# A change to a kernel

A Trainium2 kernel in raw Bass. Each change is traced through the code before it is run; then its result is given, and at the end why.

## The inputs

From the reference program:

~~~python
D_MODEL = 1024
BATCH = 1
SEQ = 1024
DEPTH = 1
DEC_BATCH = 1
DEC_SEQ = 512
PAST_LEN = 128
MIX_WIDTH = D_MODEL
HY_WIDTH = MIX_WIDTH // 2
ML_WIDTH = MIX_WIDTH - HY_WIDTH
ML_HEADS = 4
ML_HEAD_DIM = ML_WIDTH // ML_HEADS
ML_CHUNK = 64
HY_ORDER = 2
HY_EMB = 33
HY_BANDS = (HY_EMB - 1) // 2
HY_FILTER_HIDDEN = 64
HY_DECAY_TARGET = 1e-2
HY_FAST_DECAY_PCT = 0.3
HY_SLOW_DECAY_PCT = 1.5
HY_MAX_DECAY = math.log(HY_DECAY_TARGET) / HY_FAST_DECAY_PCT
HY_MIN_DECAY = math.log(HY_DECAY_TARGET) / HY_SLOW_DECAY_PCT
D_FF = 2816
EPS = 1e-6
OFF_Q = 3 * HY_WIDTH
OFF_K = OFF_Q + ML_WIDTH
OFF_V = OFF_K + ML_WIDTH
OFF_O = OFF_V + ML_WIDTH
OFF_G = OFF_O + ML_WIDTH
N_GATE = 4 * ML_HEADS
P_IN = OFF_G + N_GATE
CONV_CH = OFF_V
kernel_name = "hyena_mlstm_parallel_encoder"
F32 = jnp.float32
_drawn_inputs = setup_inputs
def setup_inputs(seed: int = 0) -> dict:
    key = jax.random.key(seed)
    ks = jax.random.split(key, 28)
    nrm = lambda k, shape, scale: jax.random.normal(k, shape, F32) * scale
    is_f = jnp.array([0.0, 1.0, 0.0, 1.0], F32)[None, :, None]
    gate_b = jnp.where(is_f > 0,
                       3.0 + 3.0 * jax.random.uniform(ks[5], (DEPTH, 4, ML_HEADS), F32),
                       0.1 * jax.random.normal(ks[6], (DEPTH, 4, ML_HEADS), F32)).reshape(DEPTH, N_GATE)
    return {
        "x_prompt": nrm(ks[0], (BATCH, SEQ, D_MODEL), 1.0),
        "x_sample": nrm(ks[1], (DEC_BATCH, DEC_SEQ, D_MODEL), 1.0),
        "norm1_g": 1.0 + nrm(ks[2], (DEPTH, D_MODEL), 0.02),
        "w_in": nrm(ks[3], (DEPTH, D_MODEL, P_IN), D_MODEL ** -0.5),
        "conv_w": nrm(ks[4], (DEPTH, 3, CONV_CH), 3 ** -0.5),
        "conv_b": nrm(ks[7], (DEPTH, CONV_CH), 0.02),
        "gate_b": gate_b,
        "filt_w1": nrm(ks[8], (DEPTH, HY_EMB, HY_FILTER_HIDDEN), HY_EMB ** -0.5),
        "filt_b1": nrm(ks[9], (DEPTH, HY_FILTER_HIDDEN), 0.1),
        "filt_freq1": 1.0 + nrm(ks[10], (DEPTH, HY_FILTER_HIDDEN), 0.1),
        "filt_w2": nrm(ks[11], (DEPTH, HY_FILTER_HIDDEN, HY_FILTER_HIDDEN), HY_FILTER_HIDDEN ** -0.5),
        "filt_b2": nrm(ks[12], (DEPTH, HY_FILTER_HIDDEN), 0.1),
        "filt_freq2": 1.0 + nrm(ks[13], (DEPTH, HY_FILTER_HIDDEN), 0.1),
        "filt_w3": nrm(ks[14], (DEPTH, HY_FILTER_HIDDEN, 2 * HY_ORDER * HY_WIDTH), HY_FILTER_HIDDEN ** -0.5),
        "hy_bias": nrm(ks[15], (DEPTH, HY_ORDER, HY_WIDTH), 0.1),
        "ml_norm_g": 1.0 + nrm(ks[16], (DEPTH, ML_WIDTH), 0.02),
        "w_out": nrm(ks[17], (DEPTH, MIX_WIDTH, D_MODEL), MIX_WIDTH ** -0.5),
        "norm2_g": 1.0 + nrm(ks[18], (DEPTH, D_MODEL), 0.02),
        "w_up": nrm(ks[19], (DEPTH, D_MODEL, 2 * D_FF), D_MODEL ** -0.5),
        "ffn_conv_w": nrm(ks[20], (DEPTH, 3, 2 * D_FF), 3 ** -0.5),
        "ffn_conv_b": nrm(ks[21], (DEPTH, 2 * D_FF), 0.02),
        "w_down": nrm(ks[22], (DEPTH, D_FF, D_MODEL), D_FF ** -0.5),
        "final_g": 1.0 + nrm(ks[23], (D_MODEL,), 0.02),
    }
def setup_inputs(seed=0):
    import zlib
    import numpy as np
    out = dict(_drawn_inputs(seed))
    spreads = {}
    factors = {'ml_norm_g': 8.0, 'norm2_g': 4.641, 'ffn_conv_b': 4.463, 'final_g': 2.894}
    for name, (base, spread) in spreads.items():
        noise = np.random.default_rng([zlib.crc32(name.encode()), seed]).standard_normal(out[name].shape)
        drawn = base * np.exp(spread * noise) if base else spread * noise
        out[name] = __import__('jax').numpy.asarray(drawn.astype(out[name].dtype))
    for name, factor in factors.items():
        out[name] = (out[name] * factor).astype(out[name].dtype)
    return out
~~~

## The kernel

This version passes the check below. Parts that the changes do not touch are left out, as marked.

~~~python
import math
from contextlib import ExitStack
import numpy as np
import concourse.bass as bass
from concourse import mybir
from concourse.alu_op_type import AluOpType as ALU
F32, F32R = mybir.dt.float32, mybir.dt.float32r
ACT = mybir.ActivationFunctionType
P = 128
D = 1024
KD = D // P
SEQS = [(0, 1024), (1024, 512)]
T = sum(n for _, n in SEQS)
TT = T // P
CH = 512
NCH = T // CH
HY = 512
HEADS, HD = 4, 128
ORDER = 2
EMB, HID = 33, 64
FF = 2816
KF = FF // P
EPS = 1e-6
CLASSES = 4
N_QK, N_MIX, N_V, N_O = 2 * HEADS, 3 * HY // P, HEADS, HEADS
IN_KINDS = ["qk"] * N_QK + ["mix"] * N_MIX + ["v"] * N_V + ["o"] * N_O + ["gate"]
FIRST_MIX = N_QK
FIRST_V = FIRST_MIX + N_MIX
# ... lines 29 to 36 stand in the diff
        return [(kind_of(n - lag), kind_of(n - lag - 2)) for lag, _ in stages]
    def step(n0, n, i):
        for lag, body in stages:
            kind = kind_of(n - lag)
            if kind is not None:
# ... lines 42 to 48 stand in the diff
            run += 1
        if run >= 4:
            with eng.Fori(0, run // 2) as i:
                step(n, n, i)
                step(n, n + 1, i)
            n += run // 2 * 2
        else:
            step(n, n, None)
            n += 1
class Phase:
    lasting = None
    def __init__(self, nc, ctx, name):
        self.nc, self.ctx, self.name, self.sems = nc, ctx, name, []
        ctx.callback(self.clear)
    def sb(self, name, shape, dt=F32):
        return self.ctx.enter_context(self.nc.sbuf_tensor(f"{self.name}_{name}", shape, dt))
    def ps(self, name, shape, dt=F32):
        return self.ctx.enter_context(self.nc.psum_tensor(f"{self.name}_{name}", shape, dt))
    def sem(self, name):
        self.sems.append(self.ctx.enter_context(self.nc.semaphore(f"{self.name}_{name}")))
        return self.sems[-1]
    def pool_dma_sem(self, name):
        return Phase.lasting.enter_context(self.nc.semaphore(f"{self.name}_{name}"))
    def clear(self):
        if self.sems:
# ... lines 74 to 76 left out
            with self.nc.Block() as block:
                @block.sync
                def _(sp):
                    for start, end in zip(starts, ends):
                        sp.sem_clear(range(start, end))
def three_pass(pe, out, w_hi, w_lo, x_hi, x_lo, first, last):
    pe.matmul(out, w_hi, x_hi, start=first, stop=False)
    pe.matmul(out, w_hi, x_lo, start=False, stop=False)
    return pe.matmul(out, w_lo, x_hi, start=False, stop=last)
def norm_transpose(nc, name, g, ident, ht_hi, ht_lo, x_dram=None, x_sb=None):
    with ExitStack() as ctx:
        p = Phase(nc, ctx, name)
        x_in = [p.sb(f"x_in{b}", [P, D]) for b in range(2)] if x_sb is None else None
        gain = p.sb("gain", [P, D])
        junk = p.sb("junk", [P, D])
        sumsq, root, rstd = (p.sb(n, [P, TT]) for n in ("sumsq", "root", "rstd"))
        eps, eps_set = p.sb("eps", [P, 1]), p.sem("eps_set")
        xn = [p.sb(f"xn{b}", [P, D]) for b in range(2)]
        bank = [p.ps(f"bank{n}", [P, 4, P]) for n in range(4)]
        x_loaded = [p.sem(f"x_loaded{b}") for b in range(2)]
        gain_loaded = p.sem("gain_loaded")
        squared, root_ready, rstd_ready = p.sem("squared"), p.sem("root_ready"), p.sem("rstd_ready")
        xn_ready, transposed = p.sem("xn_ready"), p.sem("transposed")
        hi_ready, lo_ready = p.sem("hi_ready"), p.sem("lo_ready")
        kinds = ["tile"] * TT
        def x_of(k, b):
            return x_in[b][:, :] if x_sb is None else x_sb[:, bass.ds(k, 1), :].rearrange("p a d -> p (a d)")
        with nc.Block() as block:
            @block.sync
            def _(sp):
                sp.dma_start(gain[:, :], g.rearrange("(a d) -> a d", a=1).broadcast_to([P, D])).then_inc(gain_loaded, 16)
                def load(k, b, turn, kind, before):
                    if before:
                        sp.wait_ge(xn_ready, k - 1)
                    sp.dma_start(x_in[b][:, :], x_dram[bass.ds(k, 1), :, :].rearrange("a p d -> (a p) d")
                                 ).then_inc(x_loaded[b], 16)
                if x_sb is None:
                    pipelined(sp, kinds, [(0, load)])
            @block.scalar
            def _(act):
                act.wait_ge(eps_set, 1)
                def square(k, b, turn, kind, before):
                    if x_sb is None:
                        act.wait_ge(x_loaded[b], (turn + 1) * 16)
                    act.activation(junk[:, :], x_of(k, b), ACT.Square,
                                   accum_out=sumsq[:, bass.ds(k, 1)]).then_inc(squared, 1)
                    act.wait_ge(squared, k + 1)
                    act.activation(root[:, bass.ds(k, 1)], sumsq[:, bass.ds(k, 1)], ACT.Sqrt, bias=eps[:, :],
                                   scale=1.0 / D).then_inc(root_ready, 1)
                def high(k, b, turn, kind, before):
                    for h in range(2):
                        act.wait_ge(transposed, k * 2 + h + 1)
                        act.activation(ht_hi[:, 4 * h:4 * h + 4, bass.ds(k * P, P)], bank[2 * b + h][:, :, :],
                                       ACT.Copy).then_inc(hi_ready, 1)
                pipelined(act, kinds, [(0, square), (1, high)])
            @block.vector
            def _(dve):
                dve.memset(eps[:, :], EPS).then_inc(eps_set, 1)
                dve.wait_ge(gain_loaded, 16)
                def scale(k, b, turn, kind, before):
                    dve.wait_ge(root_ready, k + 1)
                    dve.reciprocal(rstd[:, bass.ds(k, 1)], root[:, bass.ds(k, 1)]).then_inc(rstd_ready, 1)
                    if before:
                        dve.wait_ge(transposed, k * 2 - 2)
                    dve.wait_ge(rstd_ready, k + 1)
                    dve.scalar_tensor_tensor(xn[b][:, :], x_of(k, b), rstd[:, bass.ds(k, 1)], gain[:, :],
                                             ALU.mult, ALU.mult).then_inc(xn_ready, 1)
                def low(k, b, turn, kind, before):
                    for h in range(2):
                        dve.wait_ge(hi_ready, k * 2 + h + 1)
                        dve.tensor_tensor(ht_lo[:, 4 * h:4 * h + 4, bass.ds(k * P, P)], bank[2 * b + h][:, :, :],
                                          ht_hi[:, 4 * h:4 * h + 4, bass.ds(k * P, P)].bitcast(F32),
                                          ALU.subtract).then_inc(lo_ready, 1)
                pipelined(dve, kinds, [(0, scale), (1, low)])
            @block.tensor
            def _(pe):
                def turn_tiles(k, b, turn, kind, before):
                    pe.wait_ge(xn_ready, k + 1)
                    for h in range(2):
                        if before:
                            pe.wait_ge(lo_ready, k * 2 + h - 3)
                        for q in range(4):
                            c = 4 * h + q
                            last = pe.transpose(bank[2 * b + h][:, q, :], xn[b][:, c * P:(c + 1) * P], ident[:, :])
                        last.then_inc(transposed, 1)
                pipelined(pe, kinds, [(0, turn_tiles)])
def split_weights(p, w_tiles, kinds, width=D):
# ... lines 164 to 168 left out
    for kt in range(KD):
# ... lines 170 to 180 left out
        last = dve.scalar_tensor_tensor(u[:, t0:t0 + n - 1], acc[:, t0 + 1:t0 + n], w_next, u[:, t0:t0 + n - 1],
                                        ALU.mult, ALU.add)
    last.then_inc(done, 1)
def input_projection(nc, w_tiles, conv_par, gate_bias, ident, ht_hi, ht_lo, qk_d, tok_d, o_d, gates_d):
    with ExitStack() as ctx:
# ... lines 186 to 191 left out
        acc = [p.ps(f"acc{b}", [P, T]) for b in range(2)]
# ... lines 193 to 195 left out
        stored = [p.pool_dma_sem(f"stored{b}") for b in range(2)]
        hi_ready, lo_ready, multiplied = p.sem("hi_ready"), p.sem("lo_ready"), p.sem("multiplied")
# ... lines 198 to 206 left out
        with nc.Block() as block:
            @block.sync
            def _(sp):
                sp.dma_start(cp[:, :, :], conv_par).then_inc(par_loaded, 16)
                sp.dma_start(gb[:, :], gate_bias).then_inc(par_loaded, 16)
                def load(k, b, turn, kind, before):
                    if before:
                        sp.wait_ge(lo_ready, k - 1)
                    sp.dma_start(raw[b][:, :, :], w_tiles[bass.ds(k, 1), :, :, :].rearrange("a p k c -> (a p) k c")
                                 ).then_inc(raw_loaded[b], 16)
                pipelined(sp, ["w"] * len(IN_KINDS), [(0, load)])
            @block.scalar
            def _(act):
# ... lines 220 to 238 left out
                def centre(k, b, turn, kind, before):
                    if kind in ("qk", "mix"):
                        act.wait_ge(multiplied, k + 1)
                        u_free(act, k, before)
                        act.activation(u[b][:, :], acc[b][:, :], ACT.Identity,
                                       bias=cp[:, bass.ds(k, 1), 3:4].rearrange("p a b -> p (a b)"),
                                       scale=cp[:, bass.ds(k, 1), 1:2].rearrange("p a b -> p (a b)")
# ... lines 246 to 248 left out
            def _(dve):
# ... lines 250 to 254 left out
                def gather(k, b, turn, kind, before):
# ... lines 256 to 261 left out
                    else:
                        dve.wait_ge(multiplied, k + 1)
                        u_free(dve, k, before)
                        if kind == "gate":
                            dve.tensor_scalar(u[b][:, :], acc[b][:, :], gb[:, :], None, ALU.add).then_inc(u_ready, 1)
                        else:
                            dve.tensor_copy(u[b][:, :], acc[b][:, :]).then_inc(u_ready, 1)
                pipelined(dve, IN_KINDS, [(0, low), (1, gather)])
            @block.tensor
            def _(pe):
                def product(k, b, turn, kind, before):
# ... lines 273 to 275 left out
                    channel_major_product(pe, acc[b], w_hi[b], w_lo[b], ht_hi, ht_lo).then_inc(multiplied, 1)
# ... lines 277 to 290 left out
            def _(pool):
                def store(k, b, turn, kind, before):
                    if kind in ("mix", "v"):
                        pool.wait_ge(t_copied, (k - FIRST_MIX) * 3 + 3)
                        pool.dma_start(tok_d[:, :, bass.ds((k - FIRST_MIX) * P, P)].rearrange("t p c -> p t c"),
                                       out[b][:, :, :]).then_inc(stored[b], 16)
                        return
                    first, dst = {"qk": (0, qk_d), "o": (FIRST_O, o_d), "gate": (FIRST_O + N_O, gates_d)}[kind]
                    pool.wait_ge(activated, k + 1 - (0 if kind == "qk" else FIRST_O - N_QK))
                    pool.dma_start(dst[bass.ds(k - first, 1), :, :].rearrange("a p t -> (a p) t"),
                                   out[b][:, :, :].rearrange("p a b -> p (a b)")).then_inc(stored[b], 16)
                pipelined(pool, IN_KINDS, [(0, store)])
                n = len(IN_KINDS)
                pool.wait_ge(stored[0], 16 * ((n + 1) // 2))
                pool.wait_ge(stored[1], 16 * (n // 2))
def gated_up_projection(nc, w_tiles, conv_par, ht_hi, ht_lo, g_d):
    kinds = ["ff"] * (2 * KF)
    with ExitStack() as ctx:
# ... lines 309 to 314 left out
        acc = [p.ps(f"acc{b}", [P, T]) for b in range(2)]
        par_loaded, stored = p.sem("par_loaded"), p.pool_dma_sem("stored")
        raw_loaded = [p.sem(f"raw_loaded{b}") for b in range(2)]
        hi_ready, lo_ready, multiplied = p.sem("hi_ready"), p.sem("lo_ready"), p.sem("multiplied")
        centred, half_step, u_ready = p.sem("centred"), p.sem("half_step"), p.sem("u_ready")
        gate_ready, gated = p.sem("gate_ready"), p.sem("gated")
        with nc.Block() as block:
            @block.sync
            def _(sp):
                sp.dma_start(cp[:, :, :], conv_par).then_inc(par_loaded, 16)
                def load(k, b, turn, kind, before):
                    if before:
                        sp.wait_ge(lo_ready, k - 1)
                    sp.dma_start(raw[b][:, :, :], w_tiles[bass.ds(k, 1), :, :, :].rearrange("a p k c -> (a p) k c")
                                 ).then_inc(raw_loaded[b], 16)
                pipelined(sp, kinds, [(0, load)])
            @block.scalar
            def _(act):
                act.wait_ge(par_loaded, 16)
                def high(k, b, turn, kind, before):
                    act.wait_ge(raw_loaded[b], (turn + 1) * 16)
                    if before:
                        act.wait_ge(multiplied, k - 1)
                    act.activation(w_hi[b][:, :, :], raw[b][:, :, :], ACT.Copy).then_inc(hi_ready, 1)
# ... lines 339 to 344 left out
                def centre(k, b, turn, kind, before):
                    act.wait_ge(multiplied, k + 1)
                    if before:
                        act.wait_ge(gated, turn)
                    act.activation(u[b][:, :], acc[b][:, :], ACT.Identity,
                                   bias=cp[:, bass.ds(k, 1), 3:4].rearrange("p a b -> p (a b)"),
                                   scale=cp[:, bass.ds(k, 1), 1:2].rearrange("p a b -> p (a b)")
                                   ).then_inc(centred, 1)
                pipelined(act, kinds, [(0, high), (2, silu), (1, centre)])
            @block.vector
            def _(dve):
                dve.wait_ge(par_loaded, 16)
                def low(k, b, turn, kind, before):
                    dve.wait_ge(hi_ready, k + 1)
                    dve.tensor_tensor(w_lo[b][:, :, :], raw[b][:, :, :], w_hi[b][:, :, :].bitcast(F32),
                                      ALU.subtract).then_inc(lo_ready, 1)
                def gate(k, b, turn, kind, before):
                    if b == 1:
                        dve.wait_ge(gate_ready, turn + 1)
                        if before:
                            dve.wait_ge(stored, turn * 16)
                        dve.tensor_tensor(prod[:, :], sg[:, :], u[0][:, :], ALU.mult).then_inc(gated, 1)
                def gather(k, b, turn, kind, before):
                    dve.wait_ge(centred, k + 1)
                    add_neighbours(dve, u[b], acc[b],
                                   cp[:, bass.ds(k, 1), 0:1].rearrange("p a b -> p (a b)"),
                                   cp[:, bass.ds(k, 1), 2:3].rearrange("p a b -> p (a b)"),
                                   half_step, u_ready, k)
                pipelined(dve, kinds, [(0, low), (2, gate), (1, gather)])
            @block.tensor
            def _(pe):
                def product(k, b, turn, kind, before):
                    pe.wait_ge(lo_ready, k + 1)
                    if before:
                        pe.wait_ge(u_ready, k - 1)
                    channel_major_product(pe, acc[b], w_hi[b], w_lo[b], ht_hi, ht_lo).then_inc(multiplied, 1)
                pipelined(pe, kinds, [(0, product)])
            @block.gpsimd
            def _(pool):
                with pool.Fori(0, KF) as i:
# ... lines 385 to 391 stand in the diff
        w_raw = [p.sb(f"w_raw{b}", [P, half]) for b in range(2)]
        w_hi, w_lo = (p.sb(n, [P, kt_count, half], F32R) for n in ("w_hi", "w_lo"))
# ... lines 394 to 459 stand in the diff
                    def product(k, b, turn, kind, before):
                        pe.wait_ge(s_lo_ready, k + 1 + h * TT)
# ... lines 462 to 519 stand in the diff
    m = np.arange(b)[:, None]
    fwd = np.zeros((CLASSES, P, 3, b // P, b // P, P), np.float32)
    inv = np.zeros((CLASSES, P, 3, b // P, b // P, P), np.float32)
    for c in range(CLASSES):
        k = c + 8 * np.arange(b)[None, :]
        phase = 2 * np.pi * ((m * (2 * k + 1)) % (4 * n)) / (4 * n)
        for j, a in enumerate((np.cos(phase), np.sin(phase), -np.sin(phase))):
            fwd[c, :, j] = a.reshape(b // P, P, b // P, P).transpose(1, 0, 2, 3)
            inv[c, :, j] = a.T.reshape(b // P, P, b // P, P).transpose(1, 0, 2, 3)
    return fwd, inv
def filter_tables():
    zs, ts = [], []
    for _, n in SEQS:
# ... lines 533 to 536 left out
        zs.append(np.concatenate([t, np.cos(ang), -np.sin(ang)], axis=-1).astype(np.float32))
        ts.append(-t[:, 0])
    lo, hi = math.log(1e-2) / 1.5, math.log(1e-2) / 0.3
    rates = np.abs(np.linspace(lo, hi, HY, dtype=np.float32))
    return (np.ascontiguousarray(np.concatenate(zs).T), np.ascontiguousarray(np.concatenate(ts).reshape(TT, P).T),
            np.ascontiguousarray(np.broadcast_to(rates, (P, HY))))
class Chain:
    def __init__(self, eng, sem):
        self.eng, self.sem, self.count = eng, sem, 0
    def __call__(self, ins):
        ins.then_inc(self.sem, 1)
        self.count += 1
        return self.count
    def need(self, count):
        self.eng.wait_ge(self.sem, count)
def radix_stage(dve, ch, x, cr, sn, tmp):
    r, t1, t2, u, v, pp, qq, ps_, qs = (tmp(j) for j in range(9))
    n_r = ch(dve.tensor_scalar(r, x(2), RH, None, ALU.mult))
# ... lines 555 to 569 left out
        last = dve.tensor_tensor(sn(c), a, r, sign)
    return last
def hyena_hidden(nc, par, w1, z_t, h2_d):
    magic, two_pi_hi, two_pi_lo = 1.5 * 2.0 ** 23, 6.28125, 2 * math.pi - 6.28125
    limit = 3.1415925
    with ExitStack() as ctx:
# ... lines 576 to 581 left out
        acc = p.ps("acc", [HID, T])
        loaded, multiplied, step, sined, stored = (p.sem(s) for s in ("loaded", "multiplied", "step", "sined", "stored"))
        with nc.Block() as block:
            @block.sync
            def _(sp):
                sp.dma_start(z[:, :], z_t).then_inc(loaded, 16)
                sp.dma_start(w1_sb[:, :], w1).then_inc(loaded, 16)
                sp.dma_start(w2_sb[:, :], par["filt_w2"]).then_inc(loaded, 16)
                sp.dma_start(bf[:, :], par["filt_bf"]).then_inc(loaded, 16)
                sp.wait_ge(sined, 2)
                sp.dma_start(h2_d, h[:, :]).then_inc(stored, 16)
                sp.wait_ge(stored, 16)
            @block.tensor
            def _(pe):
                pe.wait_ge(loaded, 64)
                for layer, (w, src) in enumerate(((w1_sb, z), (w2_sb, h))):
                    if layer:
                        pe.wait_ge(sined, 1)
                    for c in range(NCH):
                        last = pe.matmul(acc[:, c * CH:(c + 1) * CH], w[:, :], src[:, c * CH:(c + 1) * CH],
                                         start=True, stop=True)
                    last.then_inc(multiplied, 1)
            @block.vector
            def _(dve):
                ch = Chain(dve, step)
                dve.wait_ge(loaded, 64)
                for layer in range(2):
                    dve.wait_ge(multiplied, layer + 1)
# ... lines 610 to 619 left out
            def _(act):
                for layer in range(2):
                    act.wait_ge(step, 6 * (layer + 1))
                    if layer:
                        act.wait_ge(multiplied, 2)
                    act.activation(h[:, :], x[:, :], ACT.Sin).then_inc(sined, 1)
HC = HY // 2
def hyena_filters(nc, tables, neg_t, rates, par, h2_d, k_d, power_d):
# ... lines 628 to 633 left out
    with ExitStack() as ctx:
# ... lines 635 to 651 left out
        loaded, const_set = p.sem("loaded"), p.sem("const_set")
        tab_loaded = [p.sem(f"tab_loaded{s}") for s in range(len(SEQS))]
        taps_ready, decay_ready, decayed = p.sem("taps_ready"), p.sem("decay_ready"), p.sem("decayed")
        squared, combined, added, summed = p.sem("squared"), p.sem("combined"), p.sem("added"), p.sem("summed")
# ... lines 656 to 658 left out
        with nc.Block() as block:
# ... lines 660 to 680 left out
            def _(pe):
# ... lines 682 to 692 left out
                def transform(j):
                    g, ri, half = jobs[j]
# ... lines 695 to 729 left out
            def _(act):
                def decays(g):
                    s, _ = groups[g]
                    first = SEQS[s][0] // P
                    for tt in range(nts[s]):
# ... lines 735 to 737 left out
                        act.activation(decay[m % 2][:, :], rate[:, :], ACT.Exp,
                                       scale=nt_sb[:, first + tt:first + tt + 1]).then_inc(decay_ready, 1)
# ... lines 740 to 827 left out
    lag = 2
    classes = [(j, c) for j in range(len(jobs)) for c in range(CLASSES)]
    before = [sum(sns[jobs[j][0]] for j, _ in classes[:g]) for g in range(len(classes) + 1)]
# ... lines 831 to 837 left out
        power, bias = p.sb("power", [P, len(SEQS), ORDER, HY]), p.sb("bias", [P, ORDER, HY])
# ... lines 839 to 851 left out
        sem = {x: p.sem(x) for x in names}
# ... lines 853 to 962 left out
                        act.wait_ge(sem["stored"], 16 * (HC // P) * (j - last_jobs[0]))
# ... lines 964 to 974 left out
                            "p t q -> p (t q)")).then_inc(sem["stored"], 16)
# ... lines 976 to 986 left out
                act.wait_ge(sem["stored"], 16 * (HC // P) * len(last_jobs))
# ... lines 988 to 1077 left out
        act_step, transposed, copied, stored = p.sem("act_step"), p.sem("transposed"), p.sem("copied"), p.sem("stored")
# ... lines 1079 to 1085 left out
            def _(sp):
                sp.dma_start(gi[:, :], gates_d[0, 0:GATE_P, :]).then_inc(loaded, 16)
                sp.dma_start(gf[:, :], gates_d[0, GATE_P:P, :]).then_inc(loaded, 16)
                sp.wait_ge(top_ready, 1)
                sp.dma_start(neg_max_d, top[:, :]).then_inc(stored, 16)
                sp.wait_ge(stored, 16)
            @block.scalar
            def _(act):
                act.wait_ge(loaded, 32)
                act.activation(ab[:, :], gf[:, :], ACT.Abs).then_inc(act_step, 1)
                act.wait_ge(act_step, 1)
                act.activation(ab[:, :], ab[:, :], ACT.Exp, scale=-1.0).then_inc(act_step, 1)
                act.wait_ge(act_step, 2)
                act.activation(ab[:, :], ab[:, :], ACT.Ln, bias=1.0).then_inc(soft, 1)
                act.wait_ge(m_ready, 1)
                act.activation(fl[:, :], m[:, :], ACT.Exp, scale=-1.0).then_inc(floored, 1)
# ... lines 1102 to 1126 left out
            def _(pe):
                for j, src in enumerate((a, fl)):
                    pe.wait_ge((a_ready, floored)[j], 1)
                    for tt in range(TT):
                        last = pe.transpose(tbank[j][:, tt, :], src[:, tt * P:(tt + 1) * P], ident[0:GATE_P, 0:GATE_P])
                    last.then_inc(transposed, 1)
def mlstm_heads(nc, qk_d, tok_d, o_d, neg_max_d, masks, ml_gain, a_cols, floor_cols, ident, y_d):
    jobs = [(h, s) for h in range(HEADS) for s in range(len(SEQS))]
    kinds = [f"job {j}" for j in range(len(jobs))]
# ... lines 1136 to 1138 left out
    with ExitStack() as ctx:
# ... lines 1140 to 1152 left out
        eps = p.sb("eps", [P, 1])
        gm = p.sb("gain", [P, HEADS])
# ... lines 1155 to 1160 left out
        sem = {s: p.sem(s) for s in names}
# ... lines 1162 to 1168 left out
        with nc.Block() as block:
            @block.sync
            def _(sp):
                sp.dma_start(mask[:, :, :], masks).then_inc(sem["const_loaded"], 16)
                sp.dma_start(gm[:, :], ml_gain).then_inc(sem["const_loaded"], 16)
                for h in range(HEADS):
# ... lines 1175 to 1185 left out
                    for d in range(DIRS):
                        row = neg_max_d[32 * d + h:32 * d + h + 1, :]
# ... lines 1188 to 1196 left out
            def _(pool):
                for b in range(2):
                    pool.memset(v[b][:, :, HD:W], 1.0).then_inc(sem["ones_set"], 1)
                pool.memset(eps[:, :], EPS).then_inc(sem["const_set"], 1)
                pool.wait_ge(sem["const_loaded"], 32)
                for h in range(HEADS):
                    pool.wait_ge(sem["m_loaded"], 32 * (h + 1))
                    if h:
                        pool.wait_ge(sem["exp_ready"], tiles_before[2 * h])
                    for d in range(DIRS):
                        pool.tensor_tensor(diag[d][:, :, :], neg_m[d][:, :].rearrange("p (t q) -> p t q", q=P),
                                           mask[:, d:d + 1, :].broadcast_to([P, TT, P]),
                                           ALU.add).then_inc(sem["diag_ready"], 1)
            @block.tensor
            def _(pe):
# ... lines 1212 to 1225 left out
                def attend(j, jb, turn, kind, before):
                    h, s = jobs[j]
                    nt, first = nts[s], SEQS[s][0] // P
# ... lines 1229 to 1251 left out
            def _(act):
                act.wait_ge(sem["const_set"], 1)
                def weights(j, jb, turn, kind, before):
                    h, s = jobs[j]
                    nt, first = nts[s], SEQS[s][0] // P
                    act.wait_ge(sem["diag_ready"], 2 * (h + 1))
                    for st in range(nt):
# ... lines 1259 to 1261 left out
                        for d in range(DIRS):
                            bias = a_cols[:, first + st, 32 * d + h:32 * d + h + 1]
                            dst, tile = e[d][i % 2], first + st
# ... lines 1265 to 1270 left out
                def copy_heads(j, jb, turn, kind, before):
                    nt = nts[jobs[j][1]]
                    if j:
                        act.wait_ge(sem["squared"], j)
                    for tt in range(nt):
                        i = tiles_before[j] + tt
                        act.wait_ge(sem["attended"], i + 1)
                        act.activation(hs[:, tt, :, :].rearrange("p d w -> p (d w)"), hacc[i % 2][:, 0:DIRS * W],
                                       ACT.Copy).then_inc(sem["h_copied"], 1)
                    act.wait_ge(sem["h_copied"], tiles_before[j + 1])
                    act.activation(den[:, 0:nt, :], hs[:, 0:nt, :, HD], ACT.Abs).then_inc(sem["abs_ready"], 1)
                def root(j, jb, turn, kind, before):
                    nt = nts[jobs[j][1]]
                    act.wait_ge(sem["squared"], j + 1)
# ... lines 1285 to 1288 left out
            def _(dve):
                ch = Chain(dve, sem["step"])
                dve.wait_ge(sem["const_loaded"], 32)
                def weigh(j, jb, turn, kind, before):
# ... lines 1293 to 1296 left out
                    for st in range(nt):
# ... lines 1298 to 1300 left out
                        for d in range(DIRS):
                            lo, hi = (st, nt) if d == 0 else (0, st + 1)
                            at = place(d, nt, st, lo)
# ... lines 1304 to 1306 left out
                def normalise(j, jb, turn, kind, before):
                    h, s = jobs[j]
                    nt, first = nts[s], SEQS[s][0] // P
# ... lines 1310 to 1319 left out
                    dve.reduce_sum(ss[:, 0:nt], x2[:, 0:nt, :], axis=mybir.AxisListType.X).then_inc(sem["squared"], 1)
# ... lines 1321 to 1324 left out
                    dve.tensor_tensor(hn[:, 0:nt, :], x1[:, 0:nt, :],
                                      rs[:, 0:nt].unsqueeze(2).broadcast_to([P, nt, HD]), ALU.mult).then_inc(sem["normed"], 1)
                def scale(j, jb, turn, kind, before):
                    h, s = jobs[j]
                    t0, nt = SEQS[s][0], nts[s]
                    dve.wait_ge(sem["og_loaded"], 16 * (h + 1))
                    if h:
                        dve.wait_ge(sem["y_stored"], 16 * h)
                    for tt in range(nt):
                        i = tiles_before[j] + tt
                        dve.wait_ge(sem["transposed"], i + 1)
                        cols = slice(t0 + tt * P, t0 + (tt + 1) * P)
                        dve.scalar_tensor_tensor(y[:, cols], tbank[i % 2][:, 0:P], gm[:, h:h + 1], og[:, cols],
                                                 ALU.mult, ALU.mult).then_inc(sem["scaled"], 1)
                pipelined(dve, kinds, [(0, weigh), (2, scale), (1, normalise)])
WEIGHTS = ["w_in_t", "w_out_t", "w_up_t", "w_down_t"]
def encoder(nc, a, out_prompt, out_sample):
# ... lines 1342 to 1347 left out
    tok_d = scratch("tok_scratch", (TT, P, 4 * HY))
# ... lines 1349 to 1352 left out
    g_d = scratch("g_scratch", (KF, P, T))
    with ExitStack() as whole:
        Phase.lasting = whole
        w = Phase(nc, whole, "all")
        ident = w.sb("ident", [P, P])
        ident_loaded = w.sem("ident_loaded")
        with nc.Block() as block:
            @block.sync
            def _(sp):
                sp.dma_start(ident[:, :], a["identity"]).then_inc(ident_loaded, 16)
                sp.wait_ge(ident_loaded, 16)
# ... lines 1364 to 1366 left out
        with ExitStack() as ctx:
            p = Phase(nc, ctx, "h1")
            ht_hi, ht_lo = p.sb("hi", [P, KD, T], F32R), p.sb("lo", [P, KD, T], F32R)
            norm_transpose(nc, "n1", a["norm1_g"], ident, ht_hi, ht_lo, x_dram=a["x"])
            input_projection(nc, a["w_in_t"], a["conv_par"], a["gate_bias"], ident, ht_hi, ht_lo, qk_d, tok_d, o_d, gates_d)
        long_convolutions(nc, fwd, inv, k_d, power_d, a["hy_bias"], tok_d, ident, y_d)
        with ExitStack() as ctx:
            p = Phase(nc, ctx, "cols")
            a_cols, floor_cols = p.sb("a", [P, TT, GATE_P]), p.sb("floor", [P, TT, GATE_P])
            mlstm_gates(nc, gates_d, neg_max_d, a_cols, floor_cols, ident)
            mlstm_heads(nc, qk_d, tok_d, o_d, neg_max_d, a["masks"], a["ml_gain"], a_cols, floor_cols, ident, y_d)
        x_sb = w.sb("x", [P, TT, D])
        token_major_projection(nc, "out", KD, a["w_out_t"], y_d, x_sb, x_dram=a["x"])
        with ExitStack() as ctx:
            p = Phase(nc, ctx, "h2")
# ... lines 1382 to 1389 stand in the diff
    a["x"] = np.concatenate([get["x_prompt"].reshape(-1, D), get["x_sample"].reshape(-1, D)]).reshape(TT, P, D)
    w_in = get["w_in"][0]
    hy, ml = 3 * HY, HEADS * HD
    gate_cols = np.zeros((D, P), np.float32)
    for g, row in enumerate(GATE_ROWS):
        gate_cols[:, row:row + HEADS] = w_in[:, hy + 4 * ml + g * HEADS:hy + 4 * ml + (g + 1) * HEADS]
    w = np.concatenate([w_in[:, hy:hy + 2 * ml], w_in[:, :hy], w_in[:, hy + 2 * ml:hy + 4 * ml], gate_cols], axis=1)
    def column_tiles(m):
        return m.reshape(KD, P, -1, P).transpose(2, 1, 0, 3)
    a["w_in_t"] = column_tiles(w)
    par = np.concatenate([get["conv_w"][0], get["conv_b"]], axis=0)
    par = np.concatenate([par[:, hy:], par[:, :hy]], axis=1)
    a["conv_par"] = par.reshape(4, N_CONV, P).transpose(2, 1, 0)
    bias = np.zeros((P, 1), np.float32)
    for g, row in enumerate(GATE_ROWS):
        bias[row:row + HEADS, 0] = get["gate_b"][0, g * HEADS:(g + 1) * HEADS]
    a["gate_bias"] = bias
    def halves(m):
        return m.reshape(-1, P, 2, D // 2).transpose(2, 0, 1, 3)
    def pairs(m):
        return m.reshape(m.shape[0], 2, KF, P).transpose(0, 2, 1, 3).reshape(m.shape[0], -1)
    a["w_out_t"] = halves(get["w_out"][0])
    a["w_up_t"] = column_tiles(pairs(get["w_up"][0]))
    a["w_down_t"] = halves(get["w_down"][0])
    a["ffn_par"] = pairs(np.concatenate([get["ffn_conv_w"][0], get["ffn_conv_b"]], axis=0)).reshape(4, 2 * KF, P).transpose(2, 1, 0)
# ... lines 1415 to 1418 left out
    a["norm1_g"], a["norm2_g"], a["final_g"] = get["norm1_g"][0], get["norm2_g"][0], get["final_g"]
    a["positions"], a["neg_t"], a["rates"] = filter_tables()
    for s, (_, n) in enumerate(SEQS):
# ... lines 1422 to 1439 left out
~~~

## The check

Each version is built for the chip and then run in the instruction-level simulator with its race detector on. The run must end, and the outputs must be finite and agree with the reference within bounds. A version can fail by a data race, a semaphore race, a deadlock, NaN or inf, wrong values, a read of memory that it has not written, or a refusal by the build. The simulator fills memory that was never written with NaN and refuses most reads of bytes that still belong to an earlier tile.

## Change 1, to the kernel above

~~~diff
--- before.py
+++ after.py
@@ -29,8 +29,8 @@
 FIRST_O = FIRST_V + N_V
 N_CONV = N_QK + N_MIX
 GATE_ROWS = [0, 64, 32, 96]
-def pipelined(eng, kinds, stages):
-    count, deepest = len(kinds), max(lag for lag, _ in stages)
+def pipelined(eng, kinds, stages, first=0, tail=True):
+    count, deepest = len(kinds), max(lag for lag, _ in stages) if tail else 0
     def kind_of(k):
         return kinds[k] if 0 <= k < count else None
     def signature(n):
@@ -42,7 +42,7 @@
                 k0 = n - lag
                 body(i * 2 + k0 if i is not None else k0, k0 % 2,
                      i + k0 // 2 if i is not None else k0 // 2, kind, kind_of(k0 - 2))
-    n = 0
+    n = first
     while n < count + deepest:
         run = 1
         while n + run < count + deepest and signature(n + run) == signature(n):
@@ -385,7 +385,7 @@
                     pool.wait_ge(gated, i + 1)
                     pool.dma_start(g_d[bass.ds(i, 1), :, :].rearrange("a p t -> (a p) t"), prod[:, :]).then_inc(stored, 16)
                 pool.wait_ge(stored, 16 * KF)
-def token_major_projection(nc, name, kt_count, w_halves, src_d, x_sb, x_dram=None):
+def token_major_projection(nc, name, kt_count, w_halves, src_d, x_sb, x_dram=None, final=None):
     half = D // 2
     with ExitStack() as ctx:
         p = Phase(nc, ctx, name)
@@ -394,66 +394,110 @@
         s_raw = p.sb("s_raw", [P, kt_count, P])
         s_hi, s_lo = ([p.sb(f"{n}{b}", [P, kt_count, P], F32R) for b in range(2)] for n in ("s_hi", "s_lo"))
         acc = [p.ps(f"acc{b}", [P, half]) for b in range(2)]
-        x_loaded, s_loaded = p.sem("x_loaded"), p.sem("s_loaded")
+        s_loaded = p.sem("s_loaded")
+        x_loaded = [p.sem(f"x_loaded{h}") for h in range(2)]
         w_loaded = [p.sem(f"w_loaded{b}") for b in range(2)]
-        w_hi_ready, w_lo_ready = p.sem("w_hi_ready"), p.sem("w_lo_ready")
+        w_hi_ready, w_lo_ready, w_used = p.sem("w_hi_ready"), p.sem("w_lo_ready"), p.sem("w_used")
         s_hi_ready, s_lo_ready = p.sem("s_hi_ready"), p.sem("s_lo_ready")
         multiplied, added = p.sem("multiplied"), p.sem("added")
-        w_kinds, t_kinds = ["w"] * kt_count, ["t"] * TT
+        if final:
+            gain, y = p.sb("gain", [P, D]), p.sb("y", [P, D])
+            sumsq, root, rstd = (p.sb(n, [P, TT]) for n in ("sumsq", "root", "rstd"))
+            eps = p.sb("eps", [P, 1])
+            const_set, squared, root_ready = p.sem("const_set"), p.sem("squared"), p.sem("root_ready")
+            rstd_ready, y_ready, stored = p.sem("rstd_ready"), p.sem("y_ready"), p.pool_dma_sem("stored")
+        w_kinds = ["w"] * (kt_count - 1) + ["last"]
+        n_prompt = SEQS[0][1] // P
+        t_kinds = ["first"] + ["prompt"] * (n_prompt - 1) + ["sample"] * (TT - n_prompt - 1) + ["last"]
+        def row(k):
+            return x_sb[:, bass.ds(k, 1), :].rearrange("p a d -> p (a d)")
         with nc.Block() as block:
             @block.sync
             def _(sp):
-                if x_dram is not None:
-                    sp.dma_start(x_sb[:, :, :], x_dram.rearrange("t p d -> p t d")).then_inc(x_loaded, 16)
+                def load_s(h, k, b, turn, kind, before):
+                    if h or kind != "first":
+                        sp.wait_ge(s_lo_ready, k + h * TT)
+                    sp.dma_start(s_raw[:, :, :], src_d[:, :, bass.ds(k * P, P)].rearrange("k p t -> p k t")
+                                 ).then_inc(s_loaded, 16)
                 for h in range(2):
                     def load_w(k, b, turn, kind, before):
                         if h or before:
                             sp.wait_ge(w_lo_ready, k - 1 + h * kt_count)
                         sp.dma_start(w_raw[b][:, :], w_halves[h, bass.ds(k, 1), :, :].rearrange("a p c -> (a p) c")
                                      ).then_inc(w_loaded[b], 16)
-                    def load_s(k, b, turn, kind, before):
-                        if not isinstance(k, int) or h * TT + k > 0:
-                            sp.wait_ge(s_lo_ready, k + h * TT)
-                        sp.dma_start(s_raw[:, :, :], src_d[:, :, bass.ds(k * P, P)].rearrange("k p t -> p k t")
-                                     ).then_inc(s_loaded, 16)
+                    load_s(h, 0, 0, 0, "first", None)
                     pipelined(sp, w_kinds, [(0, load_w)])
-                    pipelined(sp, t_kinds, [(0, load_s)])
+                    if x_dram is not None:
+                        sp.dma_start(x_sb[:, :, h * half:(h + 1) * half], x_dram[:, :, h * half:(h + 1) * half].rearrange(
+                            "t p d -> p t d")).then_inc(x_loaded[h], 16)
+                    pipelined(sp, t_kinds, [(0, lambda *at: load_s(h, *at))], first=1)
             @block.scalar
             def _(act):
+                def high_s(h, k, b, turn, kind, before):
+                    act.wait_ge(s_loaded, (k + 1 + h * TT) * 16)
+                    if h or before:
+                        act.wait_ge(multiplied, k - 1 + h * TT)
+                    act.activation(s_hi[b][:, :, :], s_raw[:, :, :], ACT.Copy).then_inc(s_hi_ready, 1)
+                def square(k, b, turn, kind, before):
+                    act.wait_ge(added, TT + k + 1)
+                    if kind != "first":
+                        act.wait_ge(stored, k * 16)
+                    act.activation(y[:, :], row(k), ACT.Square, accum_out=sumsq[:, bass.ds(k, 1)]).then_inc(squared, 1)
+                    act.wait_ge(squared, k + 1)
+                    act.activation(root[:, bass.ds(k, 1)], sumsq[:, bass.ds(k, 1)], ACT.Sqrt, bias=eps[:, :],
+                                   scale=1.0 / D).then_inc(root_ready, 1)
+                if final:
+                    act.wait_ge(const_set, 1)
                 for h in range(2):
                     def high_w(k, b, turn, kind, before):
                         act.wait_ge(w_loaded[b], (turn + 1) * 16 + h * (kt_count // 2) * 16)
+                        if h and kind == "last":
+                            act.wait_ge(multiplied, TT)
+                        elif h:
+                            act.wait_ge(w_used, k + 1)
                         act.activation(w_hi[:, bass.ds(k, 1), :].rearrange("p a c -> p (a c)"), w_raw[b][:, :],
                                        ACT.Copy).then_inc(w_hi_ready, 1)
-                    def high_s(k, b, turn, kind, before):
-                        act.wait_ge(s_loaded, (k + 1 + h * TT) * 16)
-                        if h or before:
-                            act.wait_ge(multiplied, k - 1 + h * TT)
-                        act.activation(s_hi[b][:, :, :], s_raw[:, :, :], ACT.Copy).then_inc(s_hi_ready, 1)
-                    if h:
-                        act.wait_ge(multiplied, TT)
+                    high_s(h, 0, 0, 0, "first", None)
                     pipelined(act, w_kinds, [(0, high_w)])
-                    pipelined(act, t_kinds, [(0, high_s)])
+                    stages = [(0, lambda *at: high_s(h, *at))]
+                    if final and h:
+                        stages.append((2, square))
+                    pipelined(act, t_kinds, stages, first=1)
             @block.vector
             def _(dve):
-                if x_dram is not None:
-                    dve.wait_ge(x_loaded, 16)
+                def low_s(h, k, b, turn, kind, before):
+                    dve.wait_ge(s_hi_ready, k + 1 + h * TT)
+                    dve.tensor_tensor(s_lo[b][:, :, :], s_raw[:, :, :], s_hi[b][:, :, :].bitcast(F32),
+                                      ALU.subtract).then_inc(s_lo_ready, 1)
+                def accumulate(h, k, b, turn, kind, before):
+                    dve.wait_ge(multiplied, k + 1 + h * TT)
+                    if x_dram is not None and kind == "first":
+                        dve.wait_ge(x_loaded[h], 16)
+                    x = x_sb[:, bass.ds(k, 1), h * half:(h + 1) * half].rearrange("p a c -> p (a c)")
+                    dve.tensor_tensor(x, acc[b][:, :], x, ALU.add).then_inc(added, 1)
+                def scale(k, b, turn, kind, before):
+                    dve.wait_ge(root_ready, k + 1)
+                    dve.reciprocal(rstd[:, bass.ds(k, 1)], root[:, bass.ds(k, 1)]).then_inc(rstd_ready, 1)
+                    dve.wait_ge(rstd_ready, k + 1)
+                    dve.scalar_tensor_tensor(y[:, :], row(k), rstd[:, bass.ds(k, 1)], gain[:, :],
+                                             ALU.mult, ALU.mult).then_inc(y_ready, 1)
+                if final:
+                    dve.memset(eps[:, :], EPS).then_inc(const_set, 1)
+                    dve.wait_ge(const_set, 17)
                 for h in range(2):
                     def low_w(k, b, turn, kind, before):
                         dve.wait_ge(w_hi_ready, k + 1 + h * kt_count)
                         hi = w_hi[:, bass.ds(k, 1), :].rearrange("p a c -> p (a c)").bitcast(F32)
                         dve.tensor_tensor(w_lo[:, bass.ds(k, 1), :].rearrange("p a c -> p (a c)"), w_raw[b][:, :], hi,
                                           ALU.subtract).then_inc(w_lo_ready, 1)
-                    def low_s(k, b, turn, kind, before):
-                        dve.wait_ge(s_hi_ready, k + 1 + h * TT)
-                        dve.tensor_tensor(s_lo[b][:, :, :], s_raw[:, :, :], s_hi[b][:, :, :].bitcast(F32),
-                                          ALU.subtract).then_inc(s_lo_ready, 1)
-                    def accumulate(k, b, turn, kind, before):
-                        dve.wait_ge(multiplied, k + 1 + h * TT)
-                        x = x_sb[:, bass.ds(k, 1), h * half:(h + 1) * half].rearrange("p a c -> p (a c)")
-                        dve.tensor_tensor(x, acc[b][:, :], x, ALU.add).then_inc(added, 1)
+                    low_s(h, 0, 0, 0, "first", None)
                     pipelined(dve, w_kinds, [(0, low_w)])
-                    pipelined(dve, t_kinds, [(0, low_s), (1, accumulate)])
+                    if h:
+                        accumulate(0, TT - 1, (TT - 1) % 2, None, "last", None)
+                    stages = [(0, lambda *at: low_s(h, *at)), (1, lambda *at: accumulate(h, *at))]
+                    if final and h:
+                        stages.append((2, scale))
+                    pipelined(dve, t_kinds, stages, first=1, tail=h == 1)
             @block.tensor
             def _(pe):
                 for h in range(2):
@@ -462,58 +506,26 @@
                         if h or before:
                             pe.wait_ge(added, k - 1 + h * TT)
                         for kt in range(kt_count):
+                            if kind == "first":
+                                pe.wait_ge(w_lo_ready, h * kt_count + kt + 1)
                             last = three_pass(pe, acc[b][:, :], s_hi[b][:, kt, :], s_lo[b][:, kt, :],
                                               w_hi[:, kt, :], w_lo[:, kt, :], kt == 0, kt == kt_count - 1)
+                            if kind == "last" and h == 0 and kt < kt_count - 1:
+                                last.then_inc(w_used, 1)
                         last.then_inc(multiplied, 1)
-                    pe.wait_ge(w_lo_ready, (h + 1) * kt_count)
                     pipelined(pe, t_kinds, [(0, product)])
-def final_norm(nc, x_sb, g, out_prompt, out_sample):
-    with ExitStack() as ctx:
-        p = Phase(nc, ctx, "fin")
-        gain, junk = p.sb("gain", [P, D]), p.sb("junk", [P, D])
-        sumsq, root, rstd = (p.sb(n, [P, TT]) for n in ("sumsq", "root", "rstd"))
-        eps, eps_set = p.sb("eps", [P, 1]), p.sem("eps_set")
-        y = [p.sb(f"y{b}", [P, D]) for b in range(2)]
-        gain_loaded, squared, root_ready = p.sem("gain_loaded"), p.sem("squared"), p.sem("root_ready")
-        rstd_ready, y_ready = p.sem("rstd_ready"), p.sem("y_ready")
-        stored = [p.sem(f"stored{b}") for b in range(2)]
-        kinds = ["prompt"] * (SEQS[0][1] // P) + ["sample"] * (SEQS[1][1] // P)
-        def x_of(k):
-            return x_sb[:, bass.ds(k, 1), :].rearrange("p a d -> p (a d)")
-        with nc.Block() as block:
-            @block.sync
-            def _(sp):
-                sp.dma_start(gain[:, :], g.rearrange("(a d) -> a d", a=1).broadcast_to([P, D])).then_inc(gain_loaded, 16)
-                def store(k, b, turn, kind, before):
-                    sp.wait_ge(y_ready, k + 1)
-                    dst, first = (out_prompt, 0) if kind == "prompt" else (out_sample, SEQS[1][0])
-                    sp.dma_start(dst[0, bass.ds(k * P - first, P), :], y[b][:, :]).then_inc(stored[b], 16)
-                pipelined(sp, kinds, [(0, store)])
-                for b in range(2):
-                    sp.wait_ge(stored[b], 16 * TT // 2)
-            @block.scalar
-            def _(act):
-                act.wait_ge(eps_set, 1)
-                def square(k, b, turn, kind, before):
-                    act.activation(junk[:, :], x_of(k), ACT.Square,
-                                   accum_out=sumsq[:, bass.ds(k, 1)]).then_inc(squared, 1)
-                    act.wait_ge(squared, k + 1)
-                    act.activation(root[:, bass.ds(k, 1)], sumsq[:, bass.ds(k, 1)], ACT.Sqrt, bias=eps[:, :],
-                                   scale=1.0 / D).then_inc(root_ready, 1)
-                pipelined(act, kinds, [(0, square)])
-            @block.vector
-            def _(dve):
-                dve.memset(eps[:, :], EPS).then_inc(eps_set, 1)
-                dve.wait_ge(gain_loaded, 16)
-                def scale(k, b, turn, kind, before):
-                    dve.wait_ge(root_ready, k + 1)
-                    dve.reciprocal(rstd[:, bass.ds(k, 1)], root[:, bass.ds(k, 1)]).then_inc(rstd_ready, 1)
-                    if before:
-                        dve.wait_ge(stored[b], turn * 16)
-                    dve.wait_ge(rstd_ready, k + 1)
-                    dve.scalar_tensor_tensor(y[b][:, :], x_of(k), rstd[:, bass.ds(k, 1)], gain[:, :],
-                                             ALU.mult, ALU.mult).then_inc(y_ready, 1)
-                pipelined(dve, kinds, [(0, scale)])
+            if final:
+                @block.gpsimd
+                def _(pool):
+                    pool.dma_start(gain[:, :], final[0].rearrange("(a d) -> a d", a=1).broadcast_to([P, D])).then_inc(const_set, 16)
+                    def store(k, b, turn, kind, before):
+                        pool.wait_ge(y_ready, k + 1)
+                        prompt = kind in ("first", "prompt")
+                        dst = final[1][0 if prompt else 1]
+                        pool.dma_start(dst[0, bass.ds(k * P - (0 if prompt else SEQS[1][0]), P), :], y[:, :]
+                                       ).then_inc(stored, 16)
+                    pipelined(pool, t_kinds, [(0, store)])
+                    pool.wait_ge(stored, 16 * TT)
 C1, S1, RH = math.cos(math.pi / 8), math.sin(math.pi / 8), math.sqrt(0.5)
 def transform_tables(n):
     b = n // 4
@@ -1382,8 +1394,7 @@
             ht_hi, ht_lo = p.sb("hi", [P, KD, T], F32R), p.sb("lo", [P, KD, T], F32R)
             norm_transpose(nc, "n2", a["norm2_g"], ident, ht_hi, ht_lo, x_sb=x_sb)
             gated_up_projection(nc, a["w_up_t"], a["ffn_par"], ht_hi, ht_lo, g_d)
-        token_major_projection(nc, "down", KF, a["w_down_t"], g_d, x_sb)
-        final_norm(nc, x_sb, a["final_g"], out_prompt, out_sample)
+        token_major_projection(nc, "down", KF, a["w_down_t"], g_d, x_sb, final=(a["final_g"], (out_prompt, out_sample)))
 def laid_out(inputs):
     get = {n: np.asarray(v) for n, v in inputs.items()}
     a = {}
~~~

### Trace

1. The diff in order.
   - `pipelined` gains `first` and `tail`.
   - `token_major_projection` gains `final`. `x_loaded` becomes one semaphore per half, and `w_used` is new.
   - Under `final`: `gain`, `y`, `sumsq`, `root`, `rstd`, `eps`, and semaphores `const_set`, `squared`, `root_ready`, `rstd_ready`, `y_ready`, `stored`.
   - `w_kinds` gains "last". `t_kinds` is first, 7 prompt, 3 sample, last = 12 = TT.
   - SP hoists `load_s(h, 0)` before the weights and loads x per half.
   - ACT hoists `high_s`, waits on `w_used` and adds `square` at lag 2.
   - DVE hoists `low_s`, moves the last accumulate of half 0 into half 1, and adds `scale` at lag 2.
   - PE waits per kt in the first tile and increments `w_used` in the last tile of half 0.
   - `final_norm` is removed. A gpsimd block loads `gain` and stores `y`.

2. `pipelined`. With `first=1`, n starts at 1. With `tail=False`, `deepest` is 0, so n runs 1..11. DVE half 0 then does low_s 1..11 and accumulate 0..10. Tile 11 is left for `accumulate(0, TT - 1, ...)`, with b = 11 % 2 = 1, matching PE's `acc[1]`. For a single stage, n = 3..7 is a run of 5, so a loop covers 3..6 with b from `k0 % 2`, which is consistent. Each tile is covered once.

3. s_raw. `load_s(1, 0)` waits for `s_lo_ready >= 12`, which is low_s of tile 11. `low_s` itself follows `s_hi_ready`, so both readers are done. Each next load waits for the previous tile's `s_lo_ready`, so `s_loaded` has one DMA in flight.

4. Does `high_s(1, 0)` overwrite `s_hi[0]` under PE? It waits for `multiplied >= 11`, so tiles 0..10 are finished, and tile 11 reads `s_hi[1]`. `low_s(1, 0)` follows through `s_hi_ready >= 13`. That overlap is safe.

5. w_hi reuse. PE increments `w_used` for kt = 0..kt_count-2 in tile 11 of half 0, on the third matmul of each kt, the last to read both `w_hi[kt]` and `w_lo[kt]`. ACT k waits for `w_used >= k + 1`, and k = last waits for `multiplied >= 12`. Maximum `w_used` is 21 for KF and 7 for KD; the largest waits are 21 and 7. DVE writes `w_lo` after `w_hi_ready`, which carries that order. w_raw: k = 0 in half 1 waits for `w_lo_ready >= kt_count - 1`. The last user of slot 0 is kt_count-2, an even index for 8 and 22, so that count covers it.

6. Could the deferred accumulate deadlock? PE tile 11 in half 0 needs `added >= 10`, and DVE has done 11. PE half 1 tile 0 needs `added >= 11`, already there, with `acc[0]` last drained at tile 10. It then waits for `w_lo_ready` kt by kt, which DVE supplies before the deferred accumulate. Tile 1 needs 12, which that accumulate gives. ACT's last `high_w` needs `multiplied` 12, the end of half 0 and independent of half 1. No cycle appears.

7. x halves. `x_loaded[h]` is waited at tile 0 of each half (kind "first", reached at n = 1). The half-1 load writes columns 512..1023 while accumulates of half 0 touch columns 0..511. They are disjoint, and half 1's accumulates follow 16.

8. Final stages. ACT at n does high_s(n), then square(n-2) with `added >= 12 + n - 1`. DVE did accumulate(n-2) at its n-1 trip. DVE's scale(n-3) needs square(n-3), which ACT does at n-1. At the end, n = 13 gives square(11): `added >= 24`, and 24 increments exist. No cycle.

9. The single `y`. Square k writes it after `stored >= 16k`. ACT waits for `squared`, then increments `root_ready`. DVE overwrites `y` after that, and Pool stores it after `y_ready >= k + 1`. One store is in flight at a time, so `stored` is unambiguous. Output addressing: k = 8 gives 8*128 - 1024 = 0, k = 11 gives 384, both within 512. Pool ends with `stored >= 192`.

10. Space per partition in the down phase: x 49152, w_hi and w_lo 90112, w_raw 4096, s_raw 11264, s_hi and s_lo 45056, ident 512, gain and y 8192, statistics and eps about 148. The sum is about 208532 bytes. The Trainium skill (SBUF page) puts about 208 KiB = 212992 bytes as usable, so the printed tensors fit by about 4.4 KB. Other lasting tensors may stand in lines left out.

11. `const_set`. Incrementers: DVE `dve.memset(eps[:, :], EPS).then_inc(const_set, 1)` and Pool `pool.dma_start(gain[:, :], ...).then_inc(const_set, 16)`. Nothing orders these two; both stand first in their engines' streams. Waiters: DVE `wait_ge(const_set, 17)` and ACT `wait_ge(const_set, 1)`. The DVE wait is the full total of 17, so it is met only by both. The ACT wait is not: 1 can be supplied by the memset or by the gain DMA. The DMA engines page of the Trainium skill says each of the 16 engines of a SWDGE DMA, such as Pool's here, posts its own +1 and that an intermediate value does not tell which bytes have landed. If the DMA arrives first, ACT passes with `eps` unset.

12. Does that lead ACT to read a bad `eps`? The first Sqrt follows `added >= 13`, and every DVE `added` follows DVE's own wait for 17, hence the memset. The data is therefore ordered, and no NaN or data race on `eps` follows. That does not repair the wait: it still has two unordered increments able to meet it. In the removed `final_norm`, `eps_set` and `gain_loaded` were separate, so this ambiguity came with the merge.

13. A related fact: `const_set` comes from `p.sem`, whose group SP clears at the phase's end, yet a Pool DMA increments it. Every other printed Pool-DMA semaphore uses `pool_dma_sem`, which is outside that clear. DVE's wait for 17 does order the DMA's completion before the block's end. Lines 74 to 76 are left out and the Trainium skill does not say what a clear of such a semaphore does, so this adds only a little weight in the same direction.

14. Weighing. Buffers, banks and progress all close. The defect found is ACT's `wait_ge(const_set, 1)` against an unordered +1 and +16. It exists on every schedule because no line orders memset and DMA. The values would come out right, so the failure expected is the detector reporting a semaphore race in the down phase.

Verdict before the run: it fails with a semaphore race (chance of passing: 12 in 100).

### Result

The version failed with a semaphore race.

~~~text
SemaphoreRace: Pool (I-12767) increments semaphore 105:down_const_set from 1 to 17 and is not ordered after Activation (I-10834)'s wait for it >= 1, which can be met by DVE (I-11072) (incremented it to 1) and also by this update: on hardware the wait may pass after either.
~~~

## Trying a fix

Step 11 found this fault. The counted update is the DVE memset (I-11072), the waiter is Activation (I-10834) at `>= 1` on `down_const_set`, and the uncounted update is Pool's gain DMA (I-12767), 1 to 17. The repair gives that DMA its own semaphore, unshared with `eps`.

~~~diff
--- before.py
+++ after.py
@@ -407,4 +407,5 @@
             const_set, squared, root_ready = p.sem("const_set"), p.sem("squared"), p.sem("root_ready")
             rstd_ready, y_ready, stored = p.sem("rstd_ready"), p.sem("y_ready"), p.pool_dma_sem("stored")
+            gain_loaded = p.pool_dma_sem("gain_loaded")
         w_kinds = ["w"] * (kt_count - 1) + ["last"]
         n_prompt = SEQS[0][1] // P
@@ -484,5 +485,5 @@
                 if final:
                     dve.memset(eps[:, :], EPS).then_inc(const_set, 1)
-                    dve.wait_ge(const_set, 17)
+                    dve.wait_ge(gain_loaded, 16)
                 for h in range(2):
                     def low_w(k, b, turn, kind, before):
@@ -518,5 +519,5 @@
                 @block.gpsimd
                 def _(pool):
-                    pool.dma_start(gain[:, :], final[0].rearrange("(a d) -> a d", a=1).broadcast_to([P, D])).then_inc(const_set, 16)
+                    pool.dma_start(gain[:, :], final[0].rearrange("(a d) -> a d", a=1).broadcast_to([P, D])).then_inc(gain_loaded, 16)
                     def store(k, b, turn, kind, before):
                         pool.wait_ge(y_ready, k + 1)
~~~

`const_set` then has one increment, the memset's, and ACT's wait for 1 names it alone. `gain_loaded` has one DMA and DVE waits for its full 16. It comes from `pool_dma_sem`, as `stored` does, so the phase's clear leaves it alone. The cost is one more lasting semaphore and no SBUF. The first race may have hidden another in the new stages, but steps 3 to 9 close on a recount. Chance of passing: 88 in 100.

The patched version passed the check.

The run confirms that one semaphore for the memset and one for the gain load remove the race, and that no other fault shows in this check; the patched version was not run on a chip. The patch cures the fault. It keeps the whole change, adds no wait, and costs one lasting semaphore. No run tested `pool_dma_sem` against `p.sem` for `gain_loaded`, so that choice is not proven necessary.

## Why change 1 failed

For a wait for at least a count, an increment that the wait did not count is safe when it is ordered after the wait, or after the increments that the wait counted. Pool's gain DMA is ordered after neither ACT's wait nor the DVE memset, so either update can meet the wait for 1. A wait for the full total, such as DVE's for 17, needs both and is not named.

ACT's wait may pass before the memset, but no wrong value of `eps` follows from that. ACT first reads `eps` after `added` reaches 13, and every `added` follows DVE's wait for 17. The DMA page of the Trainium skill also asks for a semaphore dedicated to DMA, which `const_set` was not. Before the change, `final_norm` kept `eps_set` and `gain_loaded` apart.

The trace in hindsight. The verdict before the run was right, and step 11 decided it. Step 12 correctly separated the wait from the data. One clause of step 5 is false: the third matmul of each kt does not read `w_lo[kt]`. The call passes `s_hi`, `s_lo` as the first pair, so the third pass multiplies `s_lo` by `w_hi[kt]`, and the last read of `w_lo[kt]` is in the second. Matmuls complete in program order, so `w_used` on the third still covers both reads and the conclusion of step 5 stands. Recounts agree: `w_used` reaches 21 and 7, `added` reaches 24, `stored` reaches 192, and the printed tensors sum to 208532 bytes.

The program reached the simulator, so the space doubt in step 10, which left-out lines kept open, is settled. Step 13, on the clear of a Pool-incremented semaphore, rested on left-out lines. The message names no clear, so it stays open for the failing version. The patched version does not raise it, as `gain_loaded` comes from `pool_dma_sem`, outside the phase's clear.

To carry over. When a change merges two one-time setup signals (here a memset and a DMA) into one semaphore, check every wait below the full total. If an increment that the wait does not count could help to meet it, and that increment is ordered neither after the wait nor after the increments that the wait counts, it is a semaphore race even where later waits order the data.
